# A change to a kernel

A Trainium2 kernel in raw Bass. Each change is traced through the code before it is run; then its result is given, and at the end why.

## The inputs

From the reference program:

~~~python
D_MODEL = 1024
BATCH = 1
SEQ = 256
DEPTH = 1
DA_HEADS = 8
DA_HEAD_DIM = 64
DA_V_DIM = 2 * DA_HEAD_DIM
DA_QK_W = DA_HEADS * 2 * DA_HEAD_DIM
DA_V_W = DA_HEADS * DA_V_DIM
Q_BLOCK = 128
DIL_PAIRS = ((128, 1), (512, 4), (2048, 16))
DIL_HEADS_PER_GROUP = 4
DIL_HEADS = DIL_HEADS_PER_GROUP * len(DIL_PAIRS)
DIL_HEAD_DIM = 64
DIL_W = DIL_HEADS * DIL_HEAD_DIM
DIL_OUT_W = DIL_HEADS_PER_GROUP * DIL_HEAD_DIM
N_BRANCH = 2
IN_COLS = 2 * DA_QK_W + DA_V_W + 3 * DIL_W + N_BRANCH * D_MODEL
ROPE_THETA = 500000.0
ROT_DIM = 16
D_FF = 2816
EPS = 1e-6
NEG = -1e30
N_META = 16
D_HY = 512
HY_GROUPS = 8
HY_SHORT = 3
HY_EMB = 33
HY_BANDS = (HY_EMB - 1) // 2
HY_FFN = 64
HY_TARGET = 1e-2
HY_DECAY_HI = 0.3
HY_DECAY_LO = 1.5
D_RG = 1024
RG_HEADS = 8
RG_HEAD_DIM = D_RG // RG_HEADS
RG_CONV = 4
RG_C = 8.0
PEER_HEADS = 8
N_KEYS = 128
N_EXPERTS = N_KEYS * N_KEYS
D_KEY = 256
D_HALF = D_KEY // 2
PEER_TOPK = 16
PEER_CHUNK = 16
D_IN = 3 * D_HY + 2 * D_RG + 2 * D_MODEL
def setup_inputs(seed=0):
    out = dict(first_inputs(seed))
    for name, value in second_inputs(seed + 1).items():
        if name != "x":
            out[name + "_2"] = value
    return out
def setup_inputs(seed=0):
    import zlib
    import numpy as np
    out = dict(_drawn_inputs(seed))
    spreads = {}
    factors = {'g_final_2': 8.287,
     'g_mix_2': 2.815,
     'b_gate_2': 7.675,
     'hy_conv_b_2': 2.895,
     'hy_b1_2': 2.889,
     'hy_freq_2': 8.0,
     'rg_gate_b_2': 27.47,
     'g_ffn_2': 30.728,
     'rg_conv_b_2': 6.03}
    for name, (base, spread) in spreads.items():
        noise = np.random.default_rng([zlib.crc32(name.encode()), seed]).standard_normal(out[name].shape)
        drawn = base * np.exp(spread * noise) if base else spread * noise
        out[name] = __import__('jax').numpy.asarray(drawn.astype(out[name].dtype))
    for name, factor in factors.items():
        out[name] = (out[name] * factor).astype(out[name].dtype)
    return out
~~~

## The kernel

This version passes the check below. Parts that the changes do not touch are left out, as marked.

~~~python
import math
from contextlib import ExitStack
import numpy as np
import concourse.bass as bass
from concourse import mybir
F32 = mybir.dt.float32
F32R = mybir.dt.float32r
I32 = mybir.dt.int32
U32 = mybir.dt.uint32
ALU = mybir.AluOpType
ACT = mybir.ActivationFunctionType
AX = mybir.AxisListType
P = 128
D = 1024
KT = D // P
T = 256
NM = 16
L = T + NM
# ... lines 19 to 33 left out
RT = D // P
RG_C = 8.0
PH = 8
NK = 128
NA = 42
# ... lines 39 to 44 stand in the diff
STAGES = [
    ("ffn1", 3 * FT), ("qk", 28), ("va", KT), ("vd", KT), ("gates", 16), ("proj_b", 2), ("proj_a", 8),
    ("out1", 8), ("ffn2", 3 * FT), ("rgx", 8), ("hyena", 12), ("rggate", 4), ("rgg", 8), ("gl", 16),
    ("hyout", 4), ("rgout", 8), ("out2", 8), ("wq", 16), ("experts", 2 * NK),
]
START, N_CHUNKS = {}, 0
for _name, _n in STAGES:
    START[_name] = N_CHUNKS
    N_CHUNKS += _n
def _split_plan():
    by, hi, lo, before, slot = [], [], [], [], []
# ... lines 56 to 96 left out
NORMS = ["g_pre_ffn1", "g_post_ffn1", "g_pre_mix", "g_post_mix", "g_pre_ffn2", "g_post_ffn2", "g_mix_2",
# ... lines 98 to 104 left out
def build(nc, x_d, meta_d, pos_d, stream_d, cols_d, w1_d, w2_d, w3_d, zt_d, decay_d, dft_d, idft_d, mask_d, sq_d, keys_d, out_d):
    with ExitStack() as ctx:
        place = {}
        def sb(name, shape, dt=F32):
            place[name] = -(-nc.sbuf_base // 32) * 32
            return ctx.enter_context(nc.sbuf_tensor(name, shape, dt))
        def over(name, under, at, shape):
            return nc.alloc_sbuf_tensor_at(name, shape, dtype=F32R, offset=place[under] + 4 * at)
        def sem(name):
            return ctx.enter_context(nc.semaphore(name))
        ring = sb("ring", [P, NS, CW])
        x = sb("x", [P, KT, L])
        h = sb("h", [P, KT, L])
        sq = sb("sq", [P, KT, L])
        cols = sb("cols", [P, N_COLS])
# ... lines 120 to 126 stand in the diff
        arena = sb("arena", [P, NK * T])
        aux = sb("aux", [P, 6240])
        HI_AT, MORE_AT = NK * T - NW * CW, 14592
        main_hi = over("main_hi", "arena", HI_AT, [P, NW, CW])
        more_hi = over("more_hi", "arena", MORE_AT, [P, NW, CW])
        low_hi = over("low_hi", "arena", 0, [P, 2, CW])
        ring_lo = over("ring_lo", "ring", 0, [P, NS, CW])
        h_parts = over("h_hi", "sq", 0, [P, KT, L]), over("h_lo", "h", 0, [P, KT, L])
        VALUES_AT, MAPS_AT = 9472, 19712
        oa_parts = over("oa_parts", "arena", VALUES_AT, [P, 2, DA_H, T])
# ... lines 137 to 142 stand in the diff
        class Space:
            def __init__(self, base, at=0):
# ... lines 145 to 155 left out
        def col(name, n=0):
            at = COL[name] + n
            return cols[:, at:at + 1]
# ... lines 159 to 181 left out
        rope_c, rope_s = s.take(T), s.take(T)
# ... lines 183 to 185 left out
        first = s.at
        raw, rot = s.take(2, T), s.take(2, T)
        qk = s.take(28, T)
        va, vd = s.take(2, D), s.take(2, 3 * DIL_H * DH)
        sg = s.take(16, T)
# ... lines 191 to 221 left out
        pq = s.take(16, T)
# ... lines 223 to 239 left out
        chunk_done = sem("chunk_done")
        hi_ready = sem("hi_ready")
        lo_pool, lo_dve = sem("lo_pool"), sem("lo_dve")
        h_hi, h_lo = sem("h_hi"), sem("h_lo")
# ... lines 244 to 249 left out
        dve_step = sem("dve_step")
        act_step = sem("act_step")
# ... lines 252 to 257 stand in the diff
        loaded_part = [sem(f"loaded_part{n}") for n in range(KT // 2)]
        flt_pe, flt_arg, flt_sin, flt_k = sem("flt_pe"), sem("flt_arg"), sem("flt_sin"), sem("flt_k")
        lam_prod, lam_sum, lam_exp = sem("lam_prod"), sem("lam_sum"), sem("lam_exp")
# ... lines 261 to 263 left out
        raw_copied, swapped, qk_ready = sem("raw_copied"), sem("swapped"), sem("qk_ready")
        v_copied, gate_copied = sem("v_copied"), sem("gate_copied")
# ... lines 266 to 280 left out
        pq_copied, sc_out, sc_copied = sem("pq_copied"), sem("sc_out"), sem("sc_copied")
# ... lines 282 to 287 left out
        def acc(n):
            return ps[:, n // 2, (n % 2) * T:(n % 2 + 1) * T]
        def token_tiles(w):
            return ((P, slice(0, 2)), (NM, slice(2, 3)))[:1 if w == T else 2]
        def rstd(w):
            return ps[:, 7, 0:w]
        def gate_bank(n):
            return ps[:, 4 + n % 2 if n < DA_H else 7 if n == 14 else 6, 0:T]
        def real(buf, k):
            return buf[:, k, NM:L]
# ... lines 298 to 301 left out
        def hi_part(c):
            if c >= START["experts"]:
                return peer_hi[:, SLOT[c], :]
            if SLOT[c] >= 2 * NW:
# ... lines 306 to 312 stand in the diff
            return ps[:, (4, 5, 0, 1, 2, 3)[n % 6], :]
# ... lines 314 to 320 stand in the diff
            return i * step + n if step else n
        def expert_u(e):
# ... lines 323 to 329 left out
        def _(sp):
# ... lines 331 to 347 left out
        def _(pool):
# ... lines 349 to 394 left out
        def _(act_e):
            steps = [0]
            def link(ins):
                steps[0] += 1
                ins.then_inc(act_step, 1)
                act_e.wait_ge(act_step, steps[0])
# ... lines 401 to 406 left out
            def root(n, w, half=False):
                act_e.wait_ge(ssq_ready, n + 1)
                for p, c in token_tiles(w):
                    ins = A(root_t[0:p, c], ps[0:p, 6, c], ACT.Sqrt, scale=(4.0 if half else 1.0) / D, bias=(eps_half if half else eps_full)[0:p, :])
                ins.then_inc(std_ready, 1)
# ... lines 412 to 436 left out
            def hi_to(c):
                for n in range(todo[0], c + 1):
                    if BY[n]:
                        hi(n)
                todo[0] = c + 1
# ... lines 442 to 466 left out
            def ffn(f, base):
# ... lines 468 to 481 left out
                if f == 0:
                    act_e.wait_ge(rope_arg, 2)
                    A(rope_s, ang, ACT.Sin).then_inc(rope_sin, 1)
                    A(rope_c, angq, ACT.Sin).then_inc(rope_sin, 1)
# ... lines 486 to 496 left out
            act_e.dma_start(mask, mask_d).then_inc(loaded_mask, 16)
            sqrt_table()
# ... lines 499 to 515 stand in the diff
                act_e.wait_ge(chunk_done, START["qk"] + n + 1)
                if n >= 2:
                    act_e.wait_ge(swapped, n - 1)
                A(raw[:, n % 2, :], qk_bank(n)[:, 0:T], ACT.Copy).then_inc(raw_copied, 1)
                hi_to(START["qk"] + n + 5)
# ... lines 521 to 523 left out
            act_e.wait_ge(r_kept, 2)
            for b in range(4):
                A(va[:, b // 2, (b % 2) * 512:(b % 2 + 1) * 512], ps[:, b, :], ACT.Copy, scale=rstd_t[:, b // 2:b // 2 + 1]).then_inc(v_copied, 1)
            hi_to(START["gates"] + 2)
            def da_exps(hd):
# ... lines 529 to 531 left out
                for c in range(2):
                    for q in range(2):
                        A(da_p[:, hd % 2, 2 * c + q, :], ps[:, 2 * (hd % 2) + c, q * T:(q + 1) * T], ACT.Exp,
                          bias=small[:, 64 + 8 * (hd % 2) + 2 * c + q:65 + 8 * (hd % 2) + 2 * c + q], scale=DH ** -0.5,
                          accum_out=small[:, 80 + 8 * (hd % 2) + 2 * c + q:81 + 8 * (hd % 2) + 2 * c + q]).then_inc(da_exp, 1)
# ... lines 537 to 570 left out
            act_e.wait_ge(gate_copied, 13)
            A(sg[:, 0:13, :], sg[:, 0:13, :], ACT.Sigmoid).then_inc(sg_ready, 1)
            for hd in range(DA_H):
                act_e.wait_ge(oa_ready, hd + 1)
                A(oa_parts[:, 0, hd, :], oa[:, hd, :], ACT.Copy).then_inc(oa_hi, 1)
            act_e.wait_ge(gate_copied, 2 * KT)
            A(sg[:, 13:16, :], sg[:, 13:16, :], ACT.Sigmoid).then_inc(sg_ready, 1)
            for n in range(KT):
                hi_to(START["proj_a"] + n + 3)
                act_e.wait_ge(merged_ready, n + 1)
                A(merged_parts[:, 0, n, :], mix_bank(n), ACT.Copy).then_inc(merged_hi, 1)
# ... lines 582 to 590 left out
            for k in range(KT):
                act_e.wait_ge(x_ready, KT + k + 1)
                scaled_hi(4, k, "g_pre_ffn2")
            root(4, T)
            ffn(1, START["ffn2"])
            sqrt_table()
# ... lines 597 to 613 stand in the diff
            for n in range(12):
                part = (2, 1, 0)[n // 4] * HYT + n % 4
                act_e.wait_ge(chunk_done, START["hyena"] + n + 1)
                A(hu[:, n, :], in2_bank(RT + n)[:, 0:L], ACT.Identity, scale=col("hy_conv_w_2", 12 + part), bias=col("hy_conv_b_2", part)).then_inc(hy_tap, 1)
                hi_to(min(START["hyena"] + n + 5, START["rggate"] - 1))
            for d in range(2):
                for g in range(2):
                    for t in range(RT):
# ... lines 622 to 627 left out
                        A(r_g[d][:, t, :] if g == 0 else gate, gate, ACT.Sigmoid, bias=col("rg_gate_b_2", n)).then_inc(rg_sig, 1)
                    if d == 0 and g == 0:
                        for n in range(3):
                            act_e.wait_ge(vt_turned, n + 1)
                            A(vt(n)[0:LT[n][1], :], ps[0:LT[n][1], n, :], ACT.Copy).then_inc(vt_ready, 1)
                    hi_to(START["rgg"] + 1 + 2 * d + g)
            def rgg_copy(n):
                act_e.wait_ge(chunk_done, START["rgg"] + n + 1)
                A(gg[:, n, :], side_bank(n)[:, 0:T], ACT.Copy).then_inc(rgg_copied, 1)
                hi_to(START["rgg"] + n + 4)
            act_e.wait_ge(sp_ready, 2)
            for d in range(2):
                act_e.wait_ge(rg_sig, (2 * d + 1) * RT)
                for t in range(RT):
                    A(m_g[d][:, t, :], r_g[d][:, t, :], ACT.Tanh, scale=small[:, 160 + 8 * d + t:161 + 8 * d + t]).then_inc(rg_tanh, 1)
# ... lines 643 to 659 left out
            for n in range(16):
# ... lines 661 to 663 left out
                A(sgl[:, n, :], side_bank(n)[:, 0:T], ACT.Sigmoid, bias=col("b_gate_2", n)).then_inc(gl_sig, 1)
                if n < 12:
                    hi_to(START["gl"] + n + 4)
                elif n == 12:
                    act_e.wait_ge(rg_ready, 1)
                    A(gg_parts[:, 0, :, :], gg[:, :, :], ACT.Copy).then_inc(gg_hi, 1)
            hi_to(START["rgout"] + 3)
            for n in range(KT):
                hi_to(START["rgout"] + n + 3)
                act_e.wait_ge(merged2_ready, n + 1)
                A(merged2_parts[:, 0, n, :], side_bank(n)[:, 0:T], ACT.Copy).then_inc(merged2_hi, 1)
            for k in range(KT):
                hi_to(START["out2"] + k + 3)
                if k == KT - 1:
# ... lines 678 to 695 stand in the diff
            scores_out(3)
            base = START["experts"]
# ... lines 698 to 707 left out
            A(ew[:, 2, :, :], ew[:, 2, :, :], ACT.Exp).then_inc(ce_ready, 1)
# ... lines 709 to 717 left out
            def gates_out(q, i=0, step=0):
                act_e.wait_ge(g_token, i * step + (q + 1) if step else q + 1)
                t = bass.ds(i * (4 * step) + 4 * q, 4) if step else slice(4 * q, 4 * q + 4)
                A(gates_all[:, NA:NK, t], ps[:, 4 + q % 4, :].rearrange("p (t e) -> p e t", t=4)[:, NA:NK, :], ACT.Copy).then_inc(g_copied, 1)
# ... lines 722 to 751 left out
            for k in range(KT):
                act_e.wait_ge(x_ready, 4 * KT + k + 1)
# ... lines 754 to 756 left out
        def _(dve):
            steps = [0]
            V = nc.vector
            def link(ins):
                steps[0] += 1
                ins.then_inc(dve_step, 1)
                dve.wait_ge(dve_step, steps[0])
            def inverse_root(n, w):
                dve.wait_ge(std_ready, n + 1)
                for p, c in token_tiles(w):
                    ins = V.reciprocal(rstd_t[0:p, c], root_t[0:p, c])
                ins.then_inc(rstd_ready, 1)
# ... lines 769 to 790 stand in the diff
            def reduce_angle(a, q):
                link(V.tensor_scalar(q, a, 1.0 / TWO_PI, ROUND, ALU.mult, ALU.add))
                link(V.tensor_scalar(q, q, -ROUND, None, ALU.add))
                link(V.scalar_tensor_tensor(a, q, -PI1, a, ALU.mult, ALU.add))
                link(V.scalar_tensor_tensor(a, q, -PI2, a, ALU.mult, ALU.add))
                link(V.scalar_tensor_tensor(a, q, -PI3, a, ALU.mult, ALU.add))
                return V.tensor_scalar(a, a, PI_IN, -PI_IN, ALU.min, ALU.max)
            def input_lo(use, w=T):
                for k in range(KT):
                    dve.wait_ge(h_hi, use * KT + k + 1)
                    V.tensor_tensor(h_parts[1][:, k, L - w:L], h[:, k, L - w:L], h_parts[0][:, k, L - w:L].bitcast(F32), ALU.subtract).then_inc(h_lo, 1)
            def lo(c, i=0, his=0, los=0):
                dve.wait_ge(hi_ready, later(HI[c], i, his))
                V.tensor_tensor(ring_lo[:, c % NS, :], ring[:, c % NS, :], hi_part(c).bitcast(F32), ALU.subtract).then_inc(lo_dve, 1)
# ... lines 805 to 813 left out
            def rope_angles():
# ... lines 815 to 820 left out
                V.tensor_scalar(ang, ang, col("rope_sign"), None, ALU.mult).then_inc(rope_arg, 2)
            for n in (1, 2):
                V.tensor_tensor(small[:, n - 1:n], col(f"lambda_q{n}"), col(f"lambda_k{n}"), ALU.mult).then_inc(lam_prod, 1)
            lam = cols[:, COL["rg_lambda_2"]:COL["rg_lambda_2"] + 16]
            V.scalar_tensor_tensor(small[:, 32:48], lam, -1.0, lam, ALU.mult, ALU.max).then_inc(lam_e, 1)
            def filter_angle(layer):
                dve.wait_ge(flt_pe, layer + 1)
                b, at = COL[("hy_b1_2", "hy_b2_2")[layer]], COL["hy_freq_2"] + layer
                link(V.tensor_scalar(arg[0:FW, :], ps[0:FW, 7, 0:L], cols[0:FW, b:b + 1], cols[0:FW, at:at + 1], ALU.add, ALU.mult))
                reduce_angle(arg[0:FW, :], turn[0:FW, :]).then_inc(flt_arg, 1)
            def ffn(f, base):
                def one(n, done, buf):
# ... lines 833 to 839 stand in the diff
                    V.tensor_copy(ffn_act[0][:, buf, :], up).then_inc(act_hi, 1)
                    dve.wait_ge(act_hi, n)
                    V.tensor_tensor(ffn_act[1][:, buf, :], up, ffn_act[0][:, buf, :].bitcast(F32), ALU.subtract).then_inc(act_ready, 1)
# ... lines 843 to 860 left out
            residual(1)
            for k in range(KT):
# ... lines 863 to 870 stand in the diff
                    tn = LT[m][1]
                    dve.wait_ge(loaded_const, 16 * N_CONST)
# ... lines 873 to 876 left out
                    V.tensor_tensor(ksum[0:tn, m, :], kfb[0:tn, 0, :], back, ALU.add).then_inc(flt_k, 1)
                    V.tensor_tensor(kdif[0:tn, m, :], kfb[0:tn, 0, :], back, ALU.subtract).then_inc(flt_k, 1)
# ... lines 879 to 885 left out
                if n == 25:
                    dve.wait_ge(lam_exp, 2)
# ... lines 888 to 901 left out
                    V.tensor_scalar(small[:, 160:176], pl, RG_C, None, ALU.mult).then_inc(sp_ready, 1)
                    V.tensor_scalar(small[:, 176:192], pl, -RG_C, None, ALU.mult).then_inc(sp_ready, 1)
            for n in range(28):
# ... lines 905 to 908 left out
                V.tensor_tensor(qk[:, n, :], rot[:, n % 2, :], straight, ALU.add).then_inc(qk_ready, 1)
                dve.wait_ge(qk_ready, n + 1)
                between(n)
            dve.wait_ge(chunk_done, START["gates"])
            for b in range(4):
                c0, cn = (b % 2) * 512, (512, 256)[b % 2]
# ... lines 915 to 921 stand in the diff
                link(V.tensor_reduce(small[:, 48 + o:52 + o], ps[:, 2 * (hd % 2):2 * (hd % 2) + 2, :].rearrange("p c (q k) -> p c q k", q=2), AX.X, ALU.max, negate=True))
                V.tensor_scalar(small[:, 64 + o:68 + o], small[:, 48 + o:52 + o], DH ** -0.5, None, ALU.mult).then_inc(da_nbias, 1)
            def da_mix(hd):
                dve.wait_ge(da_exp, 4 * (hd + 1))
                o = 80 + 8 * (hd % 2)
                link(V.reciprocal(small[:, o:o + 4], small[:, o:o + 4]))
# ... lines 928 to 930 left out
                for q in range(2):
                    link(V.tensor_scalar(da_t[:, q, :], da_p[:, hd % 2, 2 + q, :], small[:, o + 2 + q:o + 3 + q], None, ALU.mult))
                    V.scalar_tensor_tensor(da_a[:, hd % 2, q, :], da_p[:, hd % 2, q, :], small[:, o + q:o + q + 1], da_t[:, q, :], ALU.mult, ALU.add).then_inc(da_mixed, 1)
# ... lines 934 to 982 left out
            V.tensor_scalar(sub_root_t, ps[:, 0, 0:2 * DA_H], f / P, f * EPS, ALU.mult, ALU.add).then_inc(sub_var, 1)
# ... lines 984 to 986 left out
            for hd in range(DA_H):
                dve.wait_ge(sub_spread, hd // 2 + 1)
                V.scalar_tensor_tensor(oa[:, hd, :], ot[:, hd, :], col("g_subln"), acc(hd), ALU.mult, ALU.mult).then_inc(oa_ready, 1)
# ... lines 990 to 996 left out
            def merged_low(n):
                dve.wait_ge(merged_hi, n + 1)
                V.tensor_tensor(merged_parts[:, 1, n, :], mix_bank(n), merged_parts[:, 0, n, :].bitcast(F32), ALU.subtract).then_inc(merged_lo, 1)
            for n in range(KT):
                link(V.tensor_tensor(merged[:, n, :], acc(n), sg[:, 8 + n, :], ALU.mult))
            for n in range(KT):
                dve.wait_ge(chunk_done, START["proj_a"] + n + 1)
                link(V.tensor_tensor(mix_bank(n), mix_bank(n), sg[:, n, :], ALU.mult))
                V.tensor_tensor(mix_bank(n), merged[:, n, :], mix_bank(n), ALU.add).then_inc(merged_ready, 1)
# ... lines 1006 to 1009 left out
            for k in range(KT):
                scaled_lo(2, k, "g_pre_ffn2")
# ... lines 1012 to 1020 stand in the diff
                    if j > 1:
                        dve.wait_ge(dve_step, steps[0] - 1)
                    V.scalar_tensor_tensor(xc[0][:, n, j:L], src[:, 0:L - j], col("rg_conv_w_2", j * RT + n), xc[0][:, n, j:L], ALU.mult, ALU.add).then_inc(dve_step, 1)
                    if j > 1:
                        dve.wait_ge(dve_step, steps[0])
                    ins = V.scalar_tensor_tensor(xc[1][:, n, 0:T - j], src[:, NM + j:L], col("rg_conv_w_2", (4 + j) * RT + n), xc[1][:, n, 0:T - j], ALU.mult, ALU.add)
                    steps[0] += 1
                    if j < 3:
                        ins.then_inc(dve_step, 1)
                        steps[0] += 1
                dve.wait_ge(dve_step, steps[0])
                ins.then_inc(rg_conv, 1)
            for n in range(12):
                dve.wait_ge(hy_tap, n + 1)
                src = in2_bank(RT + n)
                part = (2, 1, 0)[n // 4] * HYT + n % 4
                link(V.scalar_tensor_tensor(hu[:, n, 1:L], src[:, 0:L - 1], col("hy_conv_w_2", part), hu[:, n, 1:L], ALU.mult, ALU.add))
                V.scalar_tensor_tensor(hu[:, n, 0:L - 1], src[:, 1:L], col("hy_conv_w_2", 24 + part), hu[:, n, 0:L - 1], ALU.mult, ALU.add).then_inc(hy_conv, 1)
# ... lines 1039 to 1119 left out
            V.tensor_tensor(gg_parts[:, 1, :, :], gg[:, :, :], gg_parts[:, 0, :, :].bitcast(F32), ALU.subtract).then_inc(gg_lo, 1)
# ... lines 1121 to 1125 left out
            def merged2_low(n):
                dve.wait_ge(merged2_hi, n + 1)
                V.tensor_tensor(merged2_parts[:, 1, n, :], side_bank(n)[:, 0:T], merged2_parts[:, 0, n, :].bitcast(F32), ALU.subtract).then_inc(merged2_lo, 1)
            for n in range(KT):
# ... lines 1130 to 1132 left out
                V.tensor_tensor(mix, sgl[:, n, :], mix, ALU.add).then_inc(merged2_ready, 1)
# ... lines 1134 to 1137 left out
            for n in range(KT):
                if n + 3 < KT:
# ... lines 1140 to 1148 stand in the diff
                link(V.max(vals[:, 0:8], src))
                V.max_index(idx[:, 0:8], vals[:, 0:8], src)
                link(V.match_replace(scratch, vals[:, 0:8], src, -3.0e38))
# ... lines 1152 to 1158 left out
            for t in range(2):
# ... lines 1160 to 1166 left out
                V.tensor_tensor(ew[:, 2, t, :].rearrange("p (h k) -> p h k", k=TOPK), cv[:, t, :, :],
                                cv[:, t, :, 0:1].to_broadcast([P, PH, TOPK]), ALU.subtract).then_inc(cv_ready, 1)
# ... lines 1169 to 1261 left out
        def _(pe):
            M = nc.tensor.matmul
# ... lines 1264 to 1277 left out
            def tile(c, out, parts, ready=None):
                low(c)
                for k in range(KT):
                    if ready:
                        pe.wait_ge(ready[0], ready[1] + k + 1)
                    ins = product(out, c, k * P, parts(k), k == 0, k == KT - 1)
                return ins
            def h_real(k):
                return h_parts[0][:, k, NM:L], h_parts[1][:, k, NM:L]
            def h_all(k):
# ... lines 1288 to 1290 left out
            def sum_of(n, k, w=T):
                if n and k == 0:
                    pe.wait_ge(std_ready, n)
                pe.wait_ge(sq_ready, KT * n + k + 1)
                for t, (t0, tn) in enumerate(LT[0:2] if w == T else LT):
                    ins = M(ps[0:tn, 6, t:t + 1], squares_at(n)[:, k, t0:t0 + tn], ones[:, 0:1], start=(k == 0 and t == 0), stop=(k == KT - 1), skip_group_check=True)
                if k == KT - 1:
                    ins.then_inc(ssq_ready, 1)
            def spread_rstd(n, w=T):
                pe.wait_ge(rstd_ready, n + 1)
# ... lines 1301 to 1319 stand in the diff
                        for m in (pair, pair + 1):
                            ins = M(outs[m], hi_part(first + m)[:, k * P:(k + 1) * P], parts(k)[1], start=False, stop=(k == KT - 1), skip_group_check=True)
# ... lines 1322 to 1328 stand in the diff
            pe.wait_ge(loaded_vec, 16 * 2)
            def ffn(f, base):
                def half(j, buf, part, i=0, step=0):
                    c = ffn_up(base, j) - 1 + part
                    low(c, i, step)
                    for k in range(KT):
                        if j == 0 and part == 0:
                            pe.wait_ge(h_lo, k + 1)
                        ins = product(ps[:, 4 + buf, part * T:(part + 1) * T], c, k * P, h_real(k), k == 0, k == KT - 1)
                    ins.then_inc(chunk_done, 1)
                def first(j, buf, i=0, step=0):
# ... lines 1340 to 1360 left out
                if f == 0:
                    half(0, 0, 0)
                    half(0, 0, 1)
                    for k in range(KT):
                        sum_of(0, k)
                    half(1, 1, 0)
# ... lines 1367 to 1373 stand in the diff
                plain = 2
                if f == 0:
                    turn(2)
                    pe.wait_ge(loaded_const, 16 * N_CONST)
                    pe.wait_ge(r_kept, 1)
                    M(ps[0:FW, 7, 0:L], w1[0:2 * HB + 1, :], zt[0:2 * HB + 1, :], start=True, stop=True).then_inc(flt_pe, 1)
# ... lines 1380 to 1382 left out
                    M(ps[0:FW, 7, 0:L], w2[0:FW, :], hdn[0:FW, :], start=True, stop=True).then_inc(flt_pe, 1)
# ... lines 1384 to 1387 left out
                        turn(m, i, 2)
                pe.wait_ge(act_ready, f * FT + FT)
# ... lines 1390 to 1395 stand in the diff
                    pe.wait_ge(qk_ready, n - 1)
                if n == 0:
                    pe.wait_ge(r_kept, 2)
                M(ps[:, 6 + n % 2, 0:T], swap, raw[:, n % 2, :], start=True, stop=True).then_inc(swapped, 1)
            def between(n):
                if n == 8:
                    pe.wait_ge(iota_ready, 1)
                    pe.wait_ge(qk_ready, 6)
# ... lines 1404 to 1413 left out
                if n in (17, 20, 23):
                    m = (n - 17) // 3
                    f0, fn = LT[m]
                    pe.wait_ge(flt_k, 6 + 2 * m)
                    for d, src in ((0, ksum), (1, kdif)):
# ... lines 1419 to 1434 stand in the diff
                    between(m + 1)
                    turned = m + 1
            swap_tile(27)
            pe.wait_ge(flt_k, 12)
            pe.wait_ge(qk_ready, 26)
            for name, width, b0 in (("va", D, 0), ("vd", 3 * DIL_H * DH, 4)):
                if b0:
                    pe.wait_ge(qk_ready, 28)
# ... lines 1443 to 1544 left out
            for n in range(KT):
                if n >= 4:
                    pe.wait_ge(merged_lo, n - 3)
                elif n == 2:
                    pe.wait_ge(gate_copied, 16)
# ... lines 1550 to 1554 left out
            for n in range(2, KT):
                tile(START["out1"] + n, acc(n), merged_of).then_inc(chunk_done, 1)
                if n % 2 and n > 1:
                    sum_of(3, n - 3)
                    sum_of(3, n - 2)
# ... lines 1560 to 1576 stand in the diff
                else:
                    pe.wait_ge(hy_conv, n - 5)
                tile(START["hyena"] + n, in2_bank(RT + n)[:, 0:L], h_all).then_inc(chunk_done, 1)
            for d in range(2):
                w = L if d == 0 else T
                for g in range(2):
                    c = START["rggate"] + 2 * d + g
                    land(c)
                    for t in range(RT):
# ... lines 1586 to 1592 left out
                        M(side_bank(n)[:, 0:w], ring[:, c % NS, t * P:(t + 1) * P], xc[d][:, t, :], start=True, stop=True).then_inc(rg_gated if t < RT - 1 else chunk_done, 1)
# ... lines 1594 to 1617 left out
            for n in range(RT):
# ... lines 1619 to 1622 left out
                tile(START["rgg"] + n, side_bank(n)[:, 0:T], h_real).then_inc(chunk_done, 1)
                if n in (1, 3, 5):
                    spectrum(n // 2)
            for m in range(16):
# ... lines 1627 to 1630 left out
                tile(START["gl"] + m, side_bank(m)[:, 0:T], h_real).then_inc(chunk_done, 1)
# ... lines 1632 to 1647 left out
            opening(START["out2"], [ps[:, 0, 0:T], ps[:, 1, 0:T]], (True, True), merged2_of, merged2_hi, merged2_lo, 0)
            for n in range(2, KT):
# ... lines 1650 to 1662 stand in the diff
                    pe.wait_ge(sc_copied, 2 * (g - 1))
                for t in range(2):
# ... lines 1665 to 1675 stand in the diff
            key_scores(15)
            base = START["experts"]
            def first(e, i=0, step=0):
# ... lines 1679 to 1742 left out
def _stream(i):
# ... lines 1744 to 1760 left out
    parts = (
# ... lines 1762 to 1797 left out
def _constants():
# ... lines 1799 to 1814 left out
    for dil, half in DIL:
        seen = ((q - k) % dil == 0) & (abs(q - k) <= half * dil)
# ... lines 1817 to 1847 left out
~~~

## The check

Each version is built for the chip and then run in the instruction-level simulator with its race detector on. The run must end, and the outputs must be finite and agree with the reference within bounds. A version can fail by a data race, a semaphore race, a deadlock, NaN or inf, wrong values, a read of memory that it has not written, or a refusal by the build. The simulator fills memory that was never written with NaN and refuses most reads of bytes that still belong to an earlier tile. The race detector takes semaphore waits and drains, with what follows from them, as order. Queue order serves between TensorE's matmuls and transposes, except in the row-tile case below; on another engine it does not order a compute instruction's write after an earlier compute instruction's read, whatever the distance. It also counts as data races, when nothing orders them, two engines on one PSUM bank and 32-partition quadrant, reads included; two matmuls from different row tiles of one tiling mode into one bank and quadrant; and two Pool instructions in which different Q7 cores both read or both write the same 16 partitions, the cores being counted from each operand's start partition. A wait on an engine's compute instruction covers its earlier compute instructions. Most reads of SBUF or PSUM bytes last written under another tensor's name are refused, padding included.

## Change 1, to the kernel above

~~~diff
--- before.py
+++ after.py
@@ -39,6 +39,7 @@
 TOPK = 16
 NS = 6
 NW = 3
+EARLY = 4
 CW = 1024
 SIX = ("ffn1", "qk", "va", "vd", "ffn2", "rgx", "hyena", "wq")
 FIVE = ("rgg", "gl", "rgout", "out2")
@@ -120,7 +121,7 @@
         square = sb("square", [P, 3, P])
         ident, swap, ones = square[:, 0, :], square[:, 1, :], square[:, 2, :]
         stat = sb("stat", [P, 2, 32])
-        rstd_out = sb("rstd_out", [P, T])
+        rstd_out = sb("rstd_out", [P, L])
         root_t, rstd_t = stat[:, 0, 0:3], stat[:, 1, 0:3]
         sub_root_t, sub_rstd_t = stat[:, 0, 16:32], stat[:, 1, 16:32]
         small = sb("small", [P, 256])
@@ -137,6 +138,8 @@
         ffn_part = over("ffn_part", "arena", VALUES_AT + 2 * DA_H * T, [P, 2, 2, T])
         merged_parts = over("merged_parts", "arena", MAPS_AT, [P, 2, KT, T])
         merged2_parts = over("merged2_parts", "arena", RT * (2 * L + T), [P, 2, KT, T])
+        early_rgx = over("early_rgx_hi", "arena", 6400, [P, KT, L]), over("early_rgx_lo", "arena", 6400 + KT * L, [P, KT, L])
+        early_wq = over("early_wq_hi", "arena", 17664, [P, KT, T]), over("early_wq_lo", "arena", 17664 + KT * T, [P, KT, T])
         gg_parts = over("gg_parts", "arena", RT * (3 * L + 2 * T), [P, 2, RT, T])
         peer_split = over("peer_split", "aux", 0, [P, NW * CW + 4 * T])
         ps = ctx.enter_context(nc.psum_tensor("ps", [P, 8, 512], F32))
@@ -252,6 +255,7 @@
         sq_ready, ssq_ready, std_ready = sem("sq_ready"), sem("ssq_ready"), sem("std_ready")
         rstd_ready, rstd_spread = sem("rstd_ready"), sem("rstd_spread")
         sub_rstd, sub_spread = sem("sub_rstd"), sem("sub_spread")
+        early_hi, early_lo, early_scaled = sem("early_hi"), sem("early_lo"), sem("early_scaled")
         h_ready, x_ready = sem("h_ready"), sem("x_ready")
         y_done, gy_ready, r_kept, scaled, eps_set = sem("y_done"), sem("gy_ready"), sem("r_kept"), sem("scaled"), sem("eps_set")
         warm_set = sem("warm_set")
@@ -306,7 +310,7 @@
                 return low_hi[:, SLOT[c] - 2 * NW, :]
             return main_hi[:, SLOT[c], :] if SLOT[c] < NW else more_hi[:, SLOT[c] - NW, :]
         def qk_bank(n):
-            return ps[:, n - 3 if n in (4, 5) else (3, 0, 4, 5)[n % 4], :]
+            return ps[:, (4, 5, 0, 1, 2, 3)[n] if n < 6 else (4, 5, 0, 3)[(n - 6) % 4], :]
         def mix_bank(n):
             return ps[:, 4 + n % 4, 0:T]
         def in2_bank(n):
@@ -314,7 +318,7 @@
         def side_bank(n):
             return ps[:, (6, 7, 4, 5)[n % 4], :]
         def wq_bank(n):
-            return ps[:, (1, 3)[n] if n < 2 else 4 + n % 2, :]
+            return ps[:, (4, 5, 1, 3)[n] if n < 4 else 4 + n % 2, :]
         def squares_at(n):
             return squared if n in (0, 2, 4) else sq
         def later(n, i, step):
@@ -499,17 +503,16 @@
             hi_to(START["qk"] + 2)
             down_squares(1, 0, START["ffn1"])
             gained(1, "g_post_ffn1", True)
+            hi_to(START["qk"] + 4)
             for k in range(KT):
                 act_e.wait_ge(x_ready, k + 1)
                 scaled_hi(2, k, "g_pre_mix")
-                if k == 3:
-                    hi_to(START["qk"] + 4)
+            root(2, T)
             hi_to(START["qk"] + 5)
-            root(2, T)
             def between(n):
                 if n == 0:
                     act_e.wait_ge(lam_sum, 1)
-                    A(small[:, 4:6], ps[:, 2, 0:2], ACT.Exp).then_inc(lam_exp, 1)
+                    A(small[:, 4:6], ps[:, 3, 0:2], ACT.Exp).then_inc(lam_exp, 1)
                     act_e.wait_ge(lam_e, 1)
                     A(small[:, 16:32], small[:, 32:48], ACT.Exp, scale=-1.0).then_inc(lam_exp, 1)
             for n in range(28):
@@ -597,17 +600,20 @@
             hi_to(START["rgx"] + 2)
             down_squares(5, 1, START["ffn2"])
             gained(5, "g_post_ffn2", True)
+            hi_to(START["rgx"] + 4)
             act_e.wait_ge(loaded_const, 16 * N_CONST)
             for k in range(KT):
                 act_e.wait_ge(x_ready, 2 * KT + k + 1)
+                A(early_rgx[0][:, k, :], x[:, k, :], ACT.Copy, scale=col(NORMS[6], k)).then_inc(early_hi, 1)
                 squared_in(6, k, x[:, k, :], L)
-                if k == 3:
-                    hi_to(START["rgx"] + 4)
             root(6, L)
+            hi_to(START["rgx"] + 5)
             input_hi(0, L)
-            hi_to(START["rgx"] + 5)
             for n in range(RT):
-                act_e.wait_ge(chunk_done, START["rgx"] + n + 1)
+                if n < EARLY:
+                    act_e.wait_ge(early_scaled, n + 1)
+                else:
+                    act_e.wait_ge(chunk_done, START["rgx"] + n + 1)
                 for d in range(2):
                     A(xc[d][:, n, :], in2_bank(n)[:, 0 if d == 0 else NM:L], ACT.Identity, scale=col("rg_conv_w_2", 4 * d * RT + n), bias=col("rg_conv_b_2", d * RT + n)).then_inc(rg_tap, 1)
                 hi_to(START["rgx"] + n + 5)
@@ -678,18 +684,20 @@
                     hi_to(START["wq"] + 3)
                     sqrt_table()
                 act_e.wait_ge(x_ready, 3 * KT + k + 1)
+                A(early_wq[0][:, k, :], real(x, k), ACT.Copy, scale=col(NORMS[7], k)).then_inc(early_hi, 1)
                 squared_in(7, k, real(x, k))
             act_e.dma_start(keys, keys_d).then_inc(loaded_keys, 16)
+            hi_to(START["wq"] + 4)
             root(7, T)
             input_hi(KT)
-            hi_to(START["wq"] + 4)
             def scores_out(g):
                 for t in range(2):
                     act_e.wait_ge(sc_out, 2 * g + t + 1)
                     A(sc[:, t, 4 * g:4 * g + 4, :].rearrange("p a b -> p (a b)"), ps[:, 2 * t + g % 2, :], ACT.Copy).then_inc(sc_copied, 1)
             for n in range(16):
-                act_e.wait_ge(chunk_done, START["wq"] + n + 1)
-                A(pq[:, n, :], wq_bank(n)[:, 0:T], ACT.Copy).then_inc(pq_copied, 1)
+                if n >= EARLY:
+                    act_e.wait_ge(chunk_done, START["wq"] + n + 1)
+                    A(pq[:, n, :], wq_bank(n)[:, 0:T], ACT.Copy).then_inc(pq_copied, 1)
                 if n and n % 4 == 0:
                     scores_out(n // 4 - 1)
                 hi_to(START["wq"] + min(n + 5, 16 + NW - 1))
@@ -769,22 +777,27 @@
                 dve.wait_ge(rstd_spread, n + 1)
             def keep_rstd(n):
                 inverse_root(n, T)
-                V.tensor_copy(rstd_out[:], rstd(T)).then_inc(r_kept, 1)
+                V.tensor_copy(rstd_out[:, 0:T], rstd(T)).then_inc(r_kept, 1)
                 dve.wait_ge(r_kept, n // 2 + 1)
             def norm_in(n, name, src, dst, w):
                 inverse_root(n, w)
+                if n < 8:
+                    link(V.tensor_copy(rstd_out[:, 0:w], rstd(w)))
                 for k in range(KT):
                     V.scalar_tensor_tensor(dst(k), src(k), col(name, k), rstd(w), ALU.mult, ALU.mult).then_inc(h_ready, 1)
             def residual(n):
                 inverse_root(n, T)
                 for k in range(KT + 1):
                     if k < KT:
-                        dve.wait_ge(gy_ready, n // 2 * KT + k + 1)
-                        V.tensor_tensor(h[:, k, 0:T], h[:, k, 0:T], rstd(T), ALU.mult).then_inc(dve_step, 1)
+                        dve.wait_ge(gy_ready, n // 2 * KT + (k | 1) + 1)
+                        V.tensor_tensor(acc(k), h[:, k, 0:T], rstd(T), ALU.mult).then_inc(dve_step, 1)
                         steps[0] += 1
                     if k:
                         dve.wait_ge(dve_step, steps[0] - (k < KT))
-                        V.tensor_tensor(real(x, k - 1), real(x, k - 1), h[:, k - 1, 0:T], ALU.add).then_inc(x_ready, 1)
+                        V.tensor_tensor(real(x, k - 1), real(x, k - 1), acc(k - 1), ALU.add).then_inc(x_ready, 1)
+            def early_low(seen, k, parts, src, name):
+                dve.wait_ge(early_hi, seen + k + 1)
+                V.scalar_tensor_tensor(parts[1][:, k, :], src, col(name, k), parts[0][:, k, :].bitcast(F32), ALU.mult, ALU.subtract).then_inc(early_lo, 1)
             def scaled_lo(use, k, name):
                 dve.wait_ge(h_hi, use * KT + k + 1)
                 V.scalar_tensor_tensor(h_parts[1][:, k, NM:L], real(x, k), col(name, k), h_parts[0][:, k, NM:L].bitcast(F32), ALU.mult, ALU.subtract).then_inc(h_lo, 1)
@@ -833,7 +846,7 @@
                     dve.wait_ge(chunk_done, done)
                     both = ps[:, 4 + buf, :].rearrange("p (a t) -> p a t", a=2)
                     up = ps[:, 4 + buf, T:2 * T]
-                    V.tensor_tensor(both, both, rstd_out[:].unsqueeze(1).to_broadcast([P, 2, T]), ALU.mult).then_inc(scaled, 1)
+                    V.tensor_tensor(both, both, rstd_out[:, 0:T].unsqueeze(1).to_broadcast([P, 2, T]), ALU.mult).then_inc(scaled, 1)
                     dve.wait_ge(silu_ready, n)
                     V.tensor_tensor(up, silu[:, buf, :], up, ALU.mult).then_inc(act_gated, 1)
                     dve.wait_ge(act_gated, n)
@@ -863,8 +876,8 @@
                 scaled_lo(1, k, "g_pre_mix")
             keep_rstd(2)
             dve.wait_ge(rope_sin, 2)
-            link(V.tensor_tensor(rope_s, rope_s, rstd_out[:], ALU.mult))
-            link(V.tensor_tensor(rope_c, rope_c, rstd_out[:], ALU.mult))
+            link(V.tensor_tensor(rope_s, rope_s, rstd_out[:, 0:T], ALU.mult))
+            link(V.tensor_tensor(rope_c, rope_c, rstd_out[:, 0:T], ALU.mult))
             def between(n):
                 if n in (7, 10, 13):
                     m = (n - 7) // 3
@@ -915,7 +928,7 @@
                 V.tensor_scalar(vd[:, b // 2, c0:c0 + cn], ps[:, 4 + b, 0:cn], rstd_t[:, b // 2:b // 2 + 1], None, ALU.mult).then_inc(v_copied, 1)
             def gate_scale(n):
                 dve.wait_ge(chunk_done, START["gates"] + n + 1)
-                V.tensor_tensor(sg[:, n, :], gate_bank(n), rstd_out[:], ALU.mult).then_inc(gate_copied, 1)
+                V.tensor_tensor(sg[:, n, :], gate_bank(n), rstd_out[:, 0:T], ALU.mult).then_inc(gate_copied, 1)
             def da_max(hd):
                 dve.wait_ge(da_scores, hd + 1)
                 o = 8 * (hd % 2)
@@ -1012,9 +1025,18 @@
             keep_rstd(4)
             ffn(1, START["ffn2"])
             residual(5)
+            for k in range(KT):
+                early_low(0, k, early_rgx, x[:, k, :], NORMS[6])
             norm_in(6, NORMS[6], lambda k: x[:, k, :], lambda k: h[:, k, :], L)
+            def scale_early(n):
+                dve.wait_ge(chunk_done, START["rgx"] + n + 1)
+                V.tensor_tensor(in2_bank(n)[:, 0:L], in2_bank(n)[:, 0:L], rstd_out[:, :], ALU.mult).then_inc(early_scaled, 1)
             input_lo(3, L)
+            scale_early(0)
+            scale_early(1)
             for n in range(RT):
+                if n + 2 < EARLY:
+                    scale_early(n + 2)
                 dve.wait_ge(rg_tap, 2 * n + 2)
                 src = in2_bank(n)
                 for j in range(1, 4):
@@ -1140,9 +1162,16 @@
                     lo(START["out2"] + n + 3)
                 dve.wait_ge(chunk_done, START["out2"] + n + 1)
                 V.tensor_tensor(real(x, n), real(x, n), ps[:, n % 4, 0:T], ALU.add).then_inc(x_ready, 1)
+                if n:
+                    early_low(KT, n - 1, early_wq, real(x, n - 1), NORMS[7])
             dve.wait_ge(x_ready, 32)
+            early_low(KT, KT - 1, early_wq, real(x, KT - 1), NORMS[7])
             norm_in(7, NORMS[7], lambda k: real(x, k), lambda k: real(h, k), T)
-            input_lo(4)
+            for n in range(EARLY):
+                if n == 2:
+                    input_lo(4)
+                dve.wait_ge(chunk_done, START["wq"] + n + 1)
+                V.tensor_tensor(pq[:, n, :], wq_bank(n)[:, 0:T], rstd_out[:, 0:T], ALU.mult).then_inc(early_scaled, 1)
             tiu = ti.bitcast(U32)
             ciu = ci.bitcast(U32)
             def top16(vals, idx, src, scratch):
@@ -1301,19 +1330,27 @@
                 for t, (t0, tn) in enumerate(LT[0:2] if w == T else LT):
                     ins = spread(ps[:, 7, t0:t0 + tn], rstd_t[0:tn, t:t + 1], tn)
                 ins.then_inc(rstd_spread, 1)
-            def opening(first, outs, begins, parts, hi_sem, lo_sem, seen, n=None):
-                for k in range(KT):
-                    pe.wait_ge(hi_sem, seen + k + 1)
+            def warm_up(n):
+                for _ in range(n):
+                    M(ps[:, 6, T:T + P], ident, ident, start=True, stop=True)
+            def opening(first, outs, begins, parts, hi_sem, lo_sem, seen, n=None, late=(0, 0, 0, 0), w=T, x_seen=None):
+                for step in range(KT + max(late)):
+                    if step < KT:
+                        pe.wait_ge(hi_sem, seen + step + 1)
                     for m, out in enumerate(outs):
-                        c = first + m
+                        c, k = first + m, step - late[m]
+                        if not 0 <= k < KT:
+                            continue
                         if k == 0:
                             low(c)
+                        if k == 0 and m == 3 and x_seen:
+                            pe.wait_ge(x_ready, x_seen)
                         M(out, hi_part(c)[:, k * P:(k + 1) * P], parts(k)[0], start=(k == 0 and begins[m]), stop=False, skip_group_check=True)
                         M(out, ring_lo[:, c % NS, k * P:(k + 1) * P], parts(k)[0], start=False, stop=False, skip_group_check=True)
-                    if n is not None and k:
-                        sum_of(n, k - 1)
-                if n is not None:
-                    sum_of(n, KT - 1)
+                    if n is not None and 1 <= step <= KT:
+                        sum_of(n, step - 1, w)
+                if n is not None and not max(late):
+                    sum_of(n, KT - 1, w)
                 for pair in range(0, len(outs), 2):
                     for k in range(KT):
                         pe.wait_ge(lo_sem, seen + k + 1)
@@ -1322,7 +1359,7 @@
                             if k == KT - 1:
                                 ins.then_inc(chunk_done, 1)
                     if n is not None and pair == 0:
-                        spread_rstd(n)
+                        spread_rstd(n, w)
             pe.wait_ge(warm_set, 1)
             for _ in range(12):
                 M(ps[:, 7, 0:T], warm[:, 0:P], warm, start=True, stop=True)
@@ -1367,7 +1404,6 @@
                     spread_rstd(0)
                     half(1, 1, 1)
                 else:
-                    pe.wait_ge(gy_ready, 2 * KT)
                     opening(base, [ps[:, 4 + m // 2, m % 2 * T:(m % 2 + 1) * T] for m in range(4)], (True, False, True, False), h_real, h_hi, h_lo, 2 * KT, 4)
                 pe.wait_ge(act_ready, f * FT + 1)
                 second(0, 0, True, False)
@@ -1390,6 +1426,7 @@
                 second(FT - 1, (FT - 1) % 2, False, True)
             ffn(0, START["ffn1"])
             spread_rstd(1)
+            warm_up(6)
             def swap_tile(n):
                 pe.wait_ge(raw_copied, n + 1)
                 if n >= 2:
@@ -1419,16 +1456,15 @@
                         for k, (t0, tn) in enumerate(LT):
                             ins = M(ps[0:fn, 1 + d, :], dft[0:tn, k, d, f0:f0 + fn], src[0:tn, k, :], start=(k == 0), stop=(k == 2))
                     ins.then_inc(flt_pe, 1)
-            pe.wait_ge(gy_ready, KT)
-            opening(START["qk"], [qk_bank(m)[:, 0:T] for m in range(4)], (True,) * 4, h_real, h_hi, h_lo, KT, 2)
+            opening(START["qk"], [qk_bank(m)[:, 0:T] for m in range(4)], (True,) * 4, h_real, h_hi, h_lo, KT, 2, (0, 0, 2, 4))
             pe.wait_ge(lam_prod, 2)
-            M(ps[:, 2, 0:2], ones, small[:, 0:2], start=True, stop=True).then_inc(lam_sum, 1)
+            M(ps[:, 3, 0:2], ones, small[:, 0:2], start=True, stop=True).then_inc(lam_sum, 1)
             turned = 0
             for n in range(4, 28):
                 if n == 5:
                     pe.wait_ge(lam_exp, 1)
                 elif n > 5:
-                    pe.wait_ge(qk_ready, n - 3 if n in (6, 7) or n > 9 else n - 7)
+                    pe.wait_ge(qk_ready, n - 5 if n < 9 else n - 3)
                 tile(START["qk"] + n, qk_bank(n)[:, 0:T], h_real).then_inc(chunk_done, 1)
                 for m in range(turned, min(turned + 2, n)):
                     swap_tile(m)
@@ -1560,17 +1596,16 @@
             for k in range(KT - 2, KT):
                 sum_of(3, k)
             spread_rstd(3)
+            warm_up(6)
             ffn(1, START["ffn2"])
             spread_rstd(5)
-            for k in range(KT):
-                sum_of(6, k, L)
-            pe.wait_ge(x_ready, 3 * KT)
-            spread_rstd(6, L)
-            opening(START["rgx"], [in2_bank(m)[:, 0:L] for m in range(4)], (True,) * 4, h_all, h_hi, h_lo, 3 * KT)
+            warm_up(6)
+            opening(START["rgx"], [in2_bank(m)[:, 0:L] for m in range(4)], (True,) * 4, lambda k: (early_rgx[0][:, k, :], early_rgx[1][:, k, :]),
+                    early_hi, early_lo, 0, 6, (0, 0, 2, 4), L)
             for n in range(4, RT):
                 if n >= 6:
                     pe.wait_ge(rg_conv, n - 5)
-                tile(START["rgx"] + n, in2_bank(n)[:, 0:L], h_all).then_inc(chunk_done, 1)
+                tile(START["rgx"] + n, in2_bank(n)[:, 0:L], h_all, (h_lo, 3 * KT) if n == EARLY else None).then_inc(chunk_done, 1)
             for n in range(12):
                 if n < 6:
                     pe.wait_ge(rg_conv, n + 3)
@@ -1650,13 +1685,12 @@
                 if n >= 4:
                     pe.wait_ge(x_ready, 24 + n - 3)
                 tile(START["out2"] + n, ps[:, n % 4, 0:T], merged2_of).then_inc(chunk_done, 1)
-            for k in range(KT):
-                sum_of(7, k)
-            pe.wait_ge(x_ready, 32)
-            spread_rstd(7)
             def key_scores(n):
                 g = n // 4
-                pe.wait_ge(pq_copied, n + 1)
+                if n < EARLY:
+                    pe.wait_ge(early_scaled, EARLY + n + 1)
+                else:
+                    pe.wait_ge(pq_copied, n - EARLY + 1)
                 if n == 0:
                     pe.wait_ge(loaded_keys, 16)
                 if n % 4 == 0 and g >= 2:
@@ -1665,11 +1699,16 @@
                     ins = M(ps[:, 2 * t + g % 2, (n % 4) * P:(n % 4 + 1) * P], pq[:, n, t * P:(t + 1) * P], keys[:, n, :], start=True, stop=True)
                     if n % 4 == 3:
                         ins.then_inc(sc_out, 1)
-            opening(START["wq"], [wq_bank(m)[:, 0:T] for m in range(4)], (True,) * 4, h_real, h_hi, h_lo, 4 * KT)
+            pe.wait_ge(x_ready, 3 * KT + 6)
+            opening(START["wq"], [wq_bank(m)[:, 0:T] for m in range(4)], (True,) * 4, lambda k: (early_wq[0][:, k, :], early_wq[1][:, k, :]),
+                    early_hi, early_lo, KT, 7, (0, 0, 0, 3), T, 4 * KT)
             turned = 0
             for n in range(4, 16):
-                pe.wait_ge(pq_copied, n - 1)
-                tile(START["wq"] + n, wq_bank(n)[:, 0:T], h_real).then_inc(chunk_done, 1)
+                if n < EARLY + 2:
+                    pe.wait_ge(early_scaled, n + 1)
+                else:
+                    pe.wait_ge(pq_copied, n - EARLY - 1)
+                tile(START["wq"] + n, wq_bank(n)[:, 0:T], h_real, (h_lo, 4 * KT) if n == EARLY else None).then_inc(chunk_done, 1)
                 for m in range(turned, min(turned + 2, n)):
                     key_scores(m)
                     turned = m + 1
~~~

### Trace

1. Hunks in order.
- `EARLY = 4`.
- `rstd_out` grows from T to L columns.
- New arena views `early_rgx` and `early_wq`.
- New semaphores `early_hi`, `early_lo`, `early_scaled`.
- `qk_bank` and `wq_bank` are remapped.
- ACT: `hi_to` and `root` move; lambda sums move to bank 3; an `early_hi` copy is added for rgx and wq; four taps wait on `early_scaled`; four `pq` copies go.
- DVE: `rstd_out` is sliced; `norm_in` keeps rstd; `residual` goes through `acc(k)`; `early_low`, `scale_early` and four `pq` scalings are new.
- PE: `warm_up` on bank 6; `opening` gains `late`, `w`, `x_seen`; two `gy_ready` waits go; the qk, rgx and wq bank waits change.

2. Space. `rstd_out` grows 64 bytes. Printed sizes: ring 24576, x/h/sq 26112, square 1536, stat 256, rstd_out 1088, small 1024, arena 131072, aux 24960, sum 210624. The Trainium skill (SBUF) gives about 208 KiB usable, leaving about 2,200 for `cols` and anything unprinted. `N_COLS` is left out. The columns visible by name come to roughly 300, about 1200 bytes. No overflow is shown.

3. Arena ranges in words. `early_rgx` is 6400 to 6400+2*8*272 = 10752. `early_wq` is 17664 to 21760. Weight parts: `low_hi` 0-2048, `more_hi` 14592-17664, `main_hi` 29696-32768. `ffn_part` is 13568-14592. None overlaps. `oa_parts` (9472-13568) and `merged_parts` (19712-23808) overlap, but their readers finished in proj_a and out1, ahead of the waits that let ACT write here. The places of `xc`, `pq`, `sc` and `keys` in the arena are left out. `merged2_parts`, which uses the same 6400, sits at `RT * (2 * L + T)`, consistent with `xc` lying lower, but that is not proof.

4. `residual`: does DVE write a bank that ACT still reads? `acc(k)` is bank k//2. The wait is `n // 2 * KT + (k | 1) + 1`: k=0 waits for 2, k=3 for 4, k=7 for 8, so both halves of a bank are gained before the write. The multiply takes h from SBUF and rstd from bank 7; the add takes x from SBUF and acc from PSUM. Each has one PSUM tensor input, as the skill's PSUM page demands. The add waits on `dve_step` for its multiply. `scaled_lo` later writes h through `h_lo`; it waits on `h_hi`, which follows `x_ready`, which follows the read of h. Closed.

5. qk opening without `gy_ready`. Banks for m=0..3 are 4, 5, 0, 1, late (0,0,2,4). Bank 0 starts at step 2, after `h_hi` KT+3, hence `x_ready` 3: adds of k=0 and 1 are done. Bank 1 starts at step 4, after `x_ready` 5: k=2 and 3 are done. Banks 4 and 5 follow the FFN's last DVE work, since x is ready only after it. The steps run 0..11, sums on steps 1..8 cover k=0..7, and `not max(late)` stops a second sum of k=7. All of pair 0's `h_lo` waits precede `spread_rstd(2)`, so bank 7 is no longer read by `residual`. Closed.

6. qk reuse. n=4 is bank 2 and n=5 bank 3; all of x is added by then, and n=5 also waits `lam_exp` 1 for ACT's read of `ps[:, 3, 0:2]`. n=6 (bank 4) needs tile 0, waits 1; n=7 needs tile 1, waits 2; n=8 (bank 0) needs tile 2, waits 3; n=9 (bank 3) needs tile 5, waits 6; n=10 needs tile 6, waits 7; n=27 (bank 5) needs tile 23, waits 24. Can n=9 starve? Swaps issued by then are 0..7, more than the six needed. Filter matmuls in banks 1 and 2 come after `qk_ready` 6, while those banks now hold tiles 3 and 4. Values projection on banks 0-3 waits 26; tiles 26 and 27 are in 4 and 5. Closed.

7. `warm_up`: `ps[:, 6, T:T + P]`, bank 6. Each call follows `spread_rstd`, which waits `rstd_ready`, which follows ACT's root read of bank 6. No one reads the result, and the next `sum_of` begins with start. `ident` was waited for with `loaded_vec`, before `ffn(0)`. Closed.

8. ffn2 opening without `gy_ready`: it writes banks 4 and 5, whose last readers finished before `merged_lo`, and sums in 6, whose last reader, ACT's root, comes before the `rstd_ready` that `spread_rstd(3)` waits for. `second` touches the accumulators after `act_ready`, hence after `residual(3)`. Closed.

9. rgx. Banks 4, 5, 0, 1, same lateness: bank 0 after `early_hi` 3, so `x_ready` 19; bank 1 after 5, so 21. `early_lo` waits reach 8. The cycle question: the opening issues all sums, ACT's `root(6, L)` answers, DVE's `norm_in` follows `early_low`, and the spread comes after pair 0. `input_hi` overwrites sq only after `h_ready`, thus after the sums read it. `hi_to(rgx+5)` needs at latest ffn2's last chunks by the six-deep ring; the hi-slot plan is left out. No cycle.

10. Scaling. `scale_early(0)` waits `chunk_done` rgx+1, then multiplies bank 4 by `rstd_out[:, :]`, all 272 columns written by `norm_in(6, ..., L)` under `link`. ACT waits `early_scaled` 1..4; DVE's taps wait `rg_tap` 2n+2. `scale_early(2)` is issued before the wait on tap 0, so ACT at n=2 is fed. Tile 4 waits `h_lo` per k and is in bank 2, free by then. Tile 6 (bank 4) waits `rg_conv` 1. Closed.

11. Does the new write of `rstd_out` follow its reads? FFN reads increment `scaled`; DVE later waits `silu_ready`, which answers it. The `scale_early` reads lead to `rg_tap`, waited for before `norm_in(7)`. Closed.

12. wq. Bank 1 needs out2 n=5, so 30: `3 * KT + 6` is 30. Bank 3 needs n=7, so 32: `x_seen` 4*KT at step 3. Banks 4 and 5 were drained by the waits in out2's opening. `early_hi` and `early_lo` run 9..16, matching `seen` KT. DVE at n=7 waits `early_hi` 15, given by ACT after x 31, so no circle. PE at step 0 needs `low(wq+2)`, converted at k=7 before ACT waits for x 32.

13. wq counts. `early_scaled` stands at 4 after rgx; pq 0..3 give 5..8, and `key_scores` waits EARLY+n+1. Tile 4 waits 5 (bank 4), tile 5 waits 6, tile 6 waits `pq_copied` 1, which is now tile 4's copy; tile 15 waits 10, tile 13's copy. `key_scores(4)` writes banks 1 and 3 after PE has waited 8, so both are drained. DVE places `input_lo` before the third scaling; PE's opening does not need it. Closed.

14. Legality: ACT Copy with a column scale into an F32R view already has a like form in `scaled_hi`. `early_low` takes two SBUF inputs starting at partition 0. The semaphores each have one incrementing engine, so no wait is met by two sources.

15. Weighing. No fault was followed to failure. The riskiest new access is DVE's and PE's sharing of banks 0 and 1 in `opening`, closed by `early_hi`/`h_hi` at steps 2 and 4. What remains is the unprinted arena layout under the `early_*` views and the unprinted slot plan. The forecast is a pass.

Verdict before the run: it passes the check (chance of passing: 82 in 100).

### Result

The version passed the check. It also gave the right result on a Trainium2 chip.

## Why change 1 passed

A near version failed with a data race:

~~~text
PsumBankConflict: PSUM bank conflict (core 0): PE WRITE(ps) and the earlier DVE READ(ps) both use PSUM bank 3, partitions 0-31, and nothing orders them: the earlier instruction is DVE instruction #902 and engine PE is only synchronized with DVE instructions through #900.
Prior Instruction I-4173 : DVE TensorTensor wait:S[chunk_done]>=278 out=[dt.float32@x_set+1920:[[2176, 128], [1, 256]]] in=[dt.float32@x_set+1920:[[2176, 128], [1, 256]], dt.float32@ps_set+1536:[[4096, 128], [1, 256]]] op=AluOpType.add  update:S[x_ready]++1
[cut]
~~~

From that version to this one:

~~~diff
--- before.py
+++ after.py
@@ -783,5 +783,5 @@
                 inverse_root(n, w)
                 if n < 8:
-                    V.tensor_copy(rstd_out[:, 0:w], rstd(w))
+                    link(V.tensor_copy(rstd_out[:, 0:w], rstd(w)))
                 for k in range(KT):
                     V.scalar_tensor_tensor(dst(k), src(k), col(name, k), rstd(w), ALU.mult, ALU.mult).then_inc(h_ready, 1)
@@ -1334,5 +1334,5 @@
                 for _ in range(n):
                     M(ps[:, 6, T:T + P], ident, ident, start=True, stop=True)
-            def opening(first, outs, begins, parts, hi_sem, lo_sem, seen, n=None, late=(0, 0, 0, 0), w=T):
+            def opening(first, outs, begins, parts, hi_sem, lo_sem, seen, n=None, late=(0, 0, 0, 0), w=T, x_seen=None):
                 for step in range(KT + max(late)):
                     if step < KT:
@@ -1344,4 +1344,6 @@
                         if k == 0:
                             low(c)
+                        if k == 0 and m == 3 and x_seen:
+                            pe.wait_ge(x_ready, x_seen)
                         M(out, hi_part(c)[:, k * P:(k + 1) * P], parts(k)[0], start=(k == 0 and begins[m]), stop=False, skip_group_check=True)
                         M(out, ring_lo[:, c % NS, k * P:(k + 1) * P], parts(k)[0], start=False, stop=False, skip_group_check=True)
@@ -1700,5 +1702,5 @@
             pe.wait_ge(x_ready, 3 * KT + 6)
             opening(START["wq"], [wq_bank(m)[:, 0:T] for m in range(4)], (True,) * 4, lambda k: (early_wq[0][:, k, :], early_wq[1][:, k, :]),
-                    early_hi, early_lo, KT, 7, (0, 0, 0, 3))
+                    early_hi, early_lo, KT, 7, (0, 0, 0, 3), T, 4 * KT)
             turned = 0
             for n in range(4, 16):
~~~

The tightest spot is the reuse of PSUM bank 3 at the end of out2. `wq_bank(3)` is now bank 3, which `ps[:, n % 4, 0:T]` also gives to out2 tile 7. DVE reads that tile in its residual add and increments `x_ready` to 32.

Tile m=3 begins at step 3. By then `early_hi` has been waited to 12, which follows only `x_ready` 28, and the earlier explicit wait gives 30. Neither covers the add for n=7. The line that does is `pe.wait_ge(x_ready, x_seen)`, with `x_seen` equal to `4 * KT`, 32.

The near version has neither the parameter nor that wait. The other line that differs, the `link` round the copy into `rstd_out`, orders that copy before DVE's own later reads of `rstd_out` and does not order PE on bank 3. Its message names a DVE add on `x_set+1920`, which is 7*272+16, reading `ps_set+1536`, which is 3*512: n=7, bank 3. PE is synchronized only through #900, and the read is #902. On the printed order #900 is likely the add for n=6; the extra reach from 30 to 31 likely comes through `low`, whose body is left out.

The rule is the checker's, printed above: two engines on one bank and quadrant need an order, reads included. The Trainium skill's PSUM page makes such a collision a hardware error. The near version on a chip is not run.

The trace in hindsight. Step 12 decided it: "Bank 3 needs n=7, so 32: `x_seen` 4*KT at step 3" is the protection whose absence the near version's message shows. The recounts in steps 5, 6, 9, 12 and 13 hold. 

Step 15 ranked banks 0 and 1 as riskiest; the near run failed on bank 3. Steps 2, 3, 8 and 9 rested partly on left-out lines: `N_COLS`, the arena places, the code around out1 and the slot plan. Step 3 also did not follow the printed overlaps of `early_rgx` with `merged2_parts` (6400 to 10496) and `gg_parts` (from 10624). The pass settles these doubts for this version in the simulator; the chip result was reported separately.

To carry over. When a matmul opening is moved ahead of the last reads of its PSUM banks, count for each bank the semaphore value its last reader reaches, and compare it with what PE has waited for at that bank's first write.
